# A change to a kernel

A Trainium2 kernel in Tile for eight cores. Each change is traced through the code before it is run; then its result is given, and at the end why.

## The inputs

From the reference program:

~~~python
D_MODEL = 1024
BATCH = 1
SEQ = 512
DEPTH = 2
N_META = 16
DN_HEADS = 4
DN_DK = 128
DN_DV = 128
DN_KEY = DN_HEADS * DN_DK
DN_VAL = DN_HEADS * DN_DV
CONV_W = 4
CHUNK = 64
SA_HEADS = 8
SA_DH = 64
SA_W = SA_HEADS * SA_DH
IDX_HEADS = 8
IDX_DH = 64
K_MAX = 256
Q_BLOCK = 128
ROPE_THETA = 10000.0
MIX_W = DN_VAL + SA_W
N_GROUPS = 4
EXP_PER_GROUP = 8
N_EXPERTS = N_GROUPS * EXP_PER_GROUP
TOP_K_IN_GROUP = 2
D_EXPERT = 256
DEEPNORM_ALPHA = (2.0 * DEPTH) ** 0.25
DEEPNORM_BETA = (8.0 * DEPTH) ** -0.25
SPLIT_SIZES = (DN_KEY, DN_KEY, DN_VAL, DN_VAL, DN_HEADS, DN_HEADS,
               SA_W, SA_W, SA_W, IDX_HEADS * IDX_DH, IDX_DH, IDX_HEADS)
SPLIT_POINTS = tuple(int(s) for s in np.cumsum(SPLIT_SIZES)[:-1])
D_IN_PROJ = int(sum(SPLIT_SIZES))
VALUE_COLS = (2, 8)
kernel_name = 'hybrid_deltanet_dsa_hmoe'
F32 = jnp.float32
_drawn_inputs = setup_float32
def setup_float32(seed: int = 0) -> dict:
    key = jax.random.key(0)
    ks = jax.random.split(key, 20)
    nrm = lambda k, shape, s: jax.random.normal(k, shape, F32) * s
    d_sc = D_MODEL ** -0.5
    col_scale = np.concatenate([np.full((s,), DEEPNORM_BETA if i in VALUE_COLS else 1.0, np.float32)
                                for i, s in enumerate(SPLIT_SIZES)])
    dt = jnp.exp(jax.random.uniform(ks[5], (DEPTH, DN_HEADS), F32, math.log(1e-3), math.log(1e-1)))
    return {
        'x': nrm(ks[0], (BATCH, SEQ, D_MODEL), 1.0),
        'meta_tokens': nrm(ks[1], (N_META, D_MODEL), 1.0),
        'w_in': nrm(ks[2], (DEPTH, D_MODEL, D_IN_PROJ), d_sc) * jnp.asarray(col_scale),
        'conv_w': nrm(ks[3], (DEPTH, CONV_W, 2 * DN_KEY + DN_VAL), CONV_W ** -0.5),
        'a_log': jnp.log(jax.random.uniform(ks[4], (DEPTH, DN_HEADS), F32, 1.0, 16.0)),
        'dt_bias': dt + jnp.log(-jnp.expm1(-dt)),
        'dn_norm_g': 1.0 + nrm(ks[6], (DEPTH, DN_DV), 0.02),
        'w_out': nrm(ks[7], (DEPTH, MIX_W, D_MODEL), MIX_W ** -0.5 * DEEPNORM_BETA),
        'ln1_g': 1.0 + nrm(ks[8], (DEPTH, D_MODEL), 0.02),
        'ln1_b': nrm(ks[9], (DEPTH, D_MODEL), 0.02),
        'w_grp': nrm(ks[10], (DEPTH, D_MODEL, N_GROUPS), d_sc),
        'b_grp': nrm(ks[11], (DEPTH, N_GROUPS), 0.01),
        'w_rtr': nrm(ks[12], (DEPTH, D_MODEL, N_EXPERTS), d_sc),
        'b_rtr': nrm(ks[13], (DEPTH, N_EXPERTS), 0.01),
        'w1': nrm(ks[14], (DEPTH, N_EXPERTS, D_MODEL, D_EXPERT), d_sc),
        'w3': nrm(ks[15], (DEPTH, N_EXPERTS, D_MODEL, D_EXPERT), d_sc),
        'w2': nrm(ks[16], (DEPTH, N_EXPERTS, D_EXPERT, D_MODEL), D_EXPERT ** -0.5 * DEEPNORM_BETA),
        'ln2_g': 1.0 + nrm(ks[17], (DEPTH, D_MODEL), 0.02),
        'ln2_b': nrm(ks[18], (DEPTH, D_MODEL), 0.02),
    }
def setup_float32(seed=0):
    import zlib
    import numpy as np
    out = dict(_drawn_inputs(seed))
    spreads = {}
    factors = {'dn_norm_g': 8.0, 'b_grp': 5.812, 'b_rtr': 6.286}
    for name, (base, spread) in spreads.items():
        noise = np.random.default_rng([zlib.crc32(name.encode()), seed]).standard_normal(out[name].shape)
        drawn = base * np.exp(spread * noise) if base else spread * noise
        out[name] = __import__('jax').numpy.asarray(drawn.astype(out[name].dtype))
    for name, factor in factors.items():
        out[name] = (out[name] * factor).astype(out[name].dtype)
    return out
def setup_inputs():
    return {k: jnp.asarray(v).astype(jnp.bfloat16) for k, v in setup_float32(0).items()}
~~~

## The kernel

This version passes the check below. Parts that the changes do not touch are left out, as marked.

~~~python
import numpy as np
import ml_dtypes
import concourse.bass as bass
from concourse import mybir
DBG = False
F32, F16, BF = mybir.dt.float32, mybir.dt.float16, mybir.dt.bfloat16
ACT = mybir.ActivationFunctionType
ALU = mybir.AluOpType
AX = mybir.AxisListType
L = 2
NT = 528
ALPHA = float((2.0 * L) ** 0.25)
NEG = -1e30
GROUPS = [list(range(8))]
OFF = 0
def input_shard_spec():
    e = ("core_a", "core_b", "hbm")
    return {
        "meta_tokens": (e, None),
        "w1": (None, e, None, None),
        "w3": (None, e, None, None),
        "w2": (None, e, None, None),
    }
def _tables():
    eye = np.eye(128)
# ... lines 26 to 51 left out
    f16 = np.concatenate([eye, perm, shift, hsum.reshape(128, 256), mk.reshape(128, 512), mkT.reshape(128, 512), cos, sin, np.tile(np.arange(64) - 1000 - OFF, (128, 1))], 1).astype(np.float16)
    triu = (r <= c).astype(np.float32)
    swap = np.zeros((128, 128), np.float32)
    swap[i, (i + 64) % 128] = 1.0
    f32 = np.concatenate([triu, triu, np.ones((128, 128)), swap, np.full((128, 10), -0.5)], 1).astype(np.float32)
    dm = np.concatenate([np.where(c > r, 0, NEG), np.where(c >= r, 0, NEG)], 1)
    cm = np.where(c <= r, 0, NEG)
    b16 = np.concatenate([eye, dm, cm], 1).astype(ml_dtypes.bfloat16)
# ... lines 60 to 74 left out
def kernel(tc, ins, outs):
    nc = tc.nc
    V, A, G, T, S = nc.vector, nc.scalar, nc.gpsimd, nc.tensor, nc.sync
# ... lines 78 to 80 left out
    def dbg(name, ap):
        if DBG:
            d = nc.dram_tensor("dbg_" + name, list(ap.shape), ap.dtype)
            G.dma_start(d[tuple(slice(None) for _ in ap.shape)], ap)
    from contextlib import ExitStack
    with ExitStack() as ctx:
        cst = ctx.enter_context(tc.sbuf_pool(name="cst", bufs=1))
# ... lines 88 to 90 left out
        s2 = ctx.enter_context(tc.sbuf_pool(name="s2", bufs=2))
        psA = ctx.enter_context(tc.psum_pool(name="psA", bufs=4))
        psm = ctx.enter_context(tc.psum_pool(name="psm", bufs=4))
        def sa(dt=F32):
            return psA.tile([128, 512 if dt == F32 else 1024], dt, tag="sa", name="sat")
        def sm(dt=F32):
            return psm.tile([128, 512 if dt == F32 else 1024], dt, tag="sm", name="smt")
        def after(a_, b_, sync=True):
            c = mybir.DependencyClass.Sync if sync else mybir.DependencyClass.NoSync
            tc.add_manual_dep(a_.ins, b_.ins.name, mybir.DependencyInfo(c, mybir.DependencyReason.DATA), reason="order")
        h = sb.tile([66, 1024], F32, name="h_own", tag="h", bufs=2)
        xn16 = sb.tile([66, 1024], F16, name="xn16", tag="xn16")
        hb = sb.tile([66, 1024], BF, name="hb", tag="h", bufs=2)
# ... lines 104 to 106 left out
        b16c = cst.tile([128, 512], BF, name="b16c")
        identb, dmask, cmask = b16c[:, 0:128], b16c[:, 128:384], b16c[:, 384:512]
        A.dma_start(identb, b16t[:, 0:128])
        A.dma_start(hb[64:66, :], ins["meta_tokens"][:, :])
        wi = wp.tile([128, 8, 584], BF, name="wi")
        S.dma_start(wi[:], ins["w_in"][0].rearrange("(p k) c -> p k c", k=8)[:, :, 3592:4176])
        hTo = s2.tile([128, 8, 66], F16, name="hTo")
# ... lines 114 to 118 left out
        c16 = cst.tile([128, 130], F16, name="c16")
        after(S.dma_start(c16[:], c16t[bass.ds(pid, 1)].rearrange("s p d -> (s p) d")), first)
        f16c = cst.tile([128, 3 * 128 + 256 + 1024 + 2 * NT + 64], F16, name="f16c")
        S.dma_start(f16c[:], f16t[:, :])
        ident, perm, shift = f16c[:, 0:128], f16c[:, 128:256], f16c[:, 256:384]
# ... lines 124 to 127 left out
        f32c = cst.tile([128, 522], F32, name="f32c")
        S.dma_start(f32c[:], f32t[:, :])
        triu2, triu, ones, swap, mhalf = f32c[:, 0:256], f32c[:, 0:128], f32c[:, 256:384], f32c[:, 384:512], f32c[:, 512:522]
        S.dma_start(b16c[:, 128:512], b16t[:, 128:512])
        coso, sino, selba = c16[:, 0:64], c16[:, 64:128], c16[:, 128:130]
        caus = cst.tile([128, 272], BF, name="caus")
        S.dma_start(caus[:], cbft[bass.ds(pid, 1)].rearrange("s p d -> (s p) d"))
        def load_small(l):
            cw = wp.tile([128, 3, 4], BF, name="cw")
# ... lines 137 to 139 left out
            with nc.allow_non_contiguous_dma(reason="small"):
# ... lines 141 to 143 left out
                hp = wp.tile([128, 4], BF, name="hp")
# ... lines 145 to 147 left out
                gb = wp.tile([128, 4, 8], BF, name="gb", bufs=2)
# ... lines 149 to 151 left out
        def load_win(l):
            wa = wp.tile([128, 8, 712], BF, name="wa")
# ... lines 154 to 156 left out
            else:
                wi_ = wp.tile([128, 8, 584], BF, name="wi")
# ... lines 159 to 162 left out
            def ld(eng, c0, n, src):
                eng.dma_start(wa[:, :, c0:c0 + n], wv[:, :, src])
# ... lines 165 to 172 left out
            cwf = wp.tile([128, 12], F32, name="cwf")
            V.tensor_copy(cwf[:], cw[:].rearrange("p a t -> p (a t)"))
            dg = wp.tile([128, 4, 384], F16, name="dg")
# ... lines 176 to 178 left out
            hpf = wp.tile([128, 4], F32, name="hpf")
            V.tensor_copy(hpf[:, 1:3], hp[:, 1:3])
            A.activation(hpf[:, 0:1], hp[:, 0:1], ACT.Exp)
            gbf = wp.tile([128, 4, 8], F32, name="gbf", bufs=2)
            V.tensor_copy(gbf[:], gb[:])
            return wa, wi_, dg, hpf, gbf
        def load_wo(l, dep=None):
            wo = wp.tile([128, 8, 1024], BF, name="wo")
# ... lines 187 to 190 left out
            wr = wp.tile([128, 8, 36], BF, name="wr")
            S.dma_start(wr[:, :, 0:4], ins["w_grp"][l].rearrange("(p k) c -> p k c", k=8))
            S.dma_start(wr[:, :, 4:36], ins["w_rtr"][l].rearrange("(p k) c -> p k c", k=8))
            br = wp.tile([1, 36], BF, name="br")
# ... lines 195 to 197 left out
        def load_moe(l, dep, free=0):
            w1 = wm.tile([128, 4, 8, 256], BF, name="w1")
            w3 = wm.tile([128, 4, 8, 256], BF, name="w3")
            w2 = wm.tile([128, 4, 2, 1024], BF, name="w2")
            for e in range(4):
                ds_ = [S.dma_start(w1[:, e], ins["w1"][l, e].rearrange("(p k) c -> p k c", k=8)),
                       S.dma_start(w3[:, e], ins["w3"][l, e].rearrange("(p k) c -> p k c", k=8)),
                       S.dma_start(w2[:, e], ins["w2"][l, e].rearrange("(f p) c -> p f c", p=128))]
                if e >= free:
                    for d in ds_:
                        after(d, dep)
            return w1, w3, w2
        def transpose_h(src, idn, dt):
            psv = sm(dt)[:, 0:1024].rearrange("p (k t) -> p k t", t=128)
            hv = src[:].rearrange("t (p k) -> t k p", k=8)
            for k in range(8):
                T.transpose(psv[:, k, 0:66], hv[:, k, :], idn[0:66, 0:66])
            return psv[:, :, 0:66]
        def bcast(hTo):
            hT = sb.tile([128, 8, 8, 66], F16, name="hT", tag="hT")
            with tc.collective(replica_groups=GROUPS, shared_outs=[hT[:]], sems=1) as cc:
                inc = cc.remote_dma_broadcast_einops(hT[:], hTo[:], remote_sem=cc.sems[0], repeat="R p k t -> S p R k t")
                trig = cc.last_trigger
                cc.wait_inc(cc.sems[0], inc, acquire=[hT[:]])
            return hT, trig
        xg = [sb.tile([128, 3 + NT], F16, name=f"xg{k}") for k in range(3)]
        for t in xg:
            V.memset(t[:, 0:3], 0.0)
        bd = sb.tile([128, 4, 128], F16, name="bd")
        V.memset(bd[:], 0.0)
        g5 = sb.tile([128, 5], F32, name="g5")
        Mv = sb.tile([128, 129], F32, name="Mv")
        V.memset(Mv[:, 0:1], 3e38)
        Mw = sb.tile([128, 129], F32, name="Mw")
        V.memset(Mw[:, 0:1], 3e38)
        snd32 = sb.tile([128, 5, 33], F32, name="snd")
        V.memset(snd32[:], 0.0)
        snd = snd32[:].bitcast(F16)
        sndS = sb.tile([128, 5, 64], F16, name="sndS")
        V.memset(sndS[:], 0.0)
        z5 = sb.tile([128, 5, 16], F32, name="z5")
        V.memset(z5[:], 0.0)
        cg = sb.tile([128, 5, 4], F32, name="cg")
        V.memset(cg[:], 0.0)
        lim = sb.tile([1, 8], F32, name="lim")
        for k in range(8):
            V.memset(lim[:, k:k + 1], 64.0 * (k + 1) - OFF)
        one16 = sb.tile([1, 66], F16, name="one16")
        V.memset(one16[:], 1.0)
        TN = [(0, 16)] + [(16 + 128 * j, 128) for j in range(4)]
        hT, htrig = bcast(hTo)
        nxt = load_win(0)
        for l in range(L):
            wa, wi, dg, hpf, gbf = nxt
            def proj(r, c0, m, al):
                pv = al()[:, 0:264].rearrange("p (R t) -> p R t", t=66)
                for k in range(8):
                    T.matmul(pv[0:m], wa[:, k, c0:c0 + m], hT[:, 4 * r:4 * r + 4, k, :], start=(k == 0), stop=(k == 7))
                return pv
            def evac(r, dst, pv, m, cp):
                x = dst[0:m, 16:NT].rearrange("p (j R t) -> p j R t", j=4, R=8)[:, :, 4 * r:4 * r + 4, :]
                cp(x, pv[0:m, :, 0:64].rearrange("p R (j t) -> p j R t", j=4))
                cp(dst[0:m, 8 * r:8 * r + 8].rearrange("p (R t) -> p R t", R=4), pv[0:m, :, 64:66])
            def pq(g, r):
                evac(r, xg[g][:, 3:3 + NT], proj(r, g * 128, 128, sm), 128, A.copy)
# ... lines 263 to 266 left out
            ik = s1.tile([128, NT], F16, name="ik", tag="x16", bufs=3)
# ... lines 268 to 273 left out
            iq = s1.tile([128, 256], F16, name="iq")
# ... lines 275 to 280 left out
            w4 = s1.tile([128, 4], F32, name="w4")
            V.tensor_copy(w4[0:64, :], pw[0:64, 0:8].rearrange("p (a b) -> p a b", b=2)[:, :, 0])
            V.tensor_copy(w4[64:128, :], pw[64:128, 0:8].rearrange("p (a b) -> p a b", b=2)[:, :, 1])
            x5 = s1.tile([128, NT], F16, name="x5", tag="x16", bufs=3)
            pq(0, 0)
            hsw = s1.tile([128, 4, 2, 128], F16, name="hsw")
            for p in range(4):
                V.tensor_scalar(hsw[:, p], hsum, w4[:, p:p + 1], None, op0=ALU.mult)
            def rope(x16, n, c, s, out, bc=1, e1=V):
                t1 = s2.tile([128, NT], F16, name="rt1", bufs=1)
                t2 = s2.tile([128, NT], F16, name="rt2", bufs=1)
                hf = n if bc > 1 else n // 2
                e1.tensor_tensor(t1[:, 0:n].rearrange("p (a b) -> p a b", a=bc), x16[:, 0:n].rearrange("p (a b) -> p a b", a=bc), c, op=ALU.mult)
                for r in range(n // hf):
                    ps = sa()
                    T.matmul(ps[:, 0:hf], perm, x16[:, r * hf:(r + 1) * hf], start=True, stop=True)
                    V.tensor_tensor(t2[:, r * hf:(r + 1) * hf].rearrange("p (a b) -> p a b", a=bc), ps[:, 0:hf].rearrange("p (a b) -> p a b", a=bc), s if bc > 1 else s[:, :, r * hf:(r + 1) * hf], op=ALU.mult)
                V.tensor_tensor(out, t1[:, 0:n], t2[:, 0:n], op=ALU.add)
            kir = s1.tile([128, NT], F16, name="kir")
            rope(ik, NT, cos.unsqueeze(1), sin.unsqueeze(1), kir[:])
            pq(0, 1)
            qir = s1.tile([128, 256], F16, name="qir")
# ... lines 303 to 307 left out
            rw = s1.tile([128, 4, NT], F16, name="rw", tag="mT")
# ... lines 309 to 322 left out
            sc = s1.tile([128, 272], F32, name="sc")
# ... lines 324 to 329 left out
            for i, (t0, n) in enumerate(TN):
                T.matmul(pba[0:n, 2 * i:2 * i + 2], x5[64:72, t0:t0 + n], selba[64:72, :], start=True, stop=True, tile_position=(64, 0))
            ba = s1.tile([128, 5, 2], F32, name="ba")
            V.tensor_copy(ba[:], pba[:, 0:10].rearrange("p (a b) -> p a b", b=2))
            sp = s1.tile([128, 8, 5], F32, name="sp")
            ax = ba[:, :, 1]
            after(A.activation(sp[:, 0], ax, ACT.Abs, bias=hpf[:, 1:2]), pre, sync=False)
            A.activation(sp[:, 1], sp[:, 0], ACT.Exp, scale=-1.0)
            lastln = A.activation(sp[:, 2], sp[:, 1], ACT.Ln, bias=1.0)
            after(A.activation(sp[:, 5], ba[:, :, 0], ACT.Exp, scale=-1.0), pre, sync=False)
            V.tensor_scalar(sp[:, 3], ax, hpf[:, 1:2], 0.0, op0=ALU.add, op1=ALU.max)
            V.tensor_tensor(sp[:, 4], sp[:, 3], sp[:, 2], op=ALU.add)
            V.memset(g5[:], 0.0)
            V.tensor_scalar(g5[:, 1:5], sp[:, 4, 1:5], hpf[:, 0:1], -1.0, op0=ALU.mult, op1=ALU.mult)
            V.tensor_scalar(g5[0:16, 0:1], sp[0:16, 4, 0:1], hpf[0:16, 0:1], -1.0, op0=ALU.mult, op1=ALU.mult)
            wk = [s1.tile([128, 272], F32, name=f"wk{k}") for k in range(2)]
# ... lines 346 to 352 left out
            sil = s1.tile([128, 5, 384], F16, name="sil")
            ss = s1.tile([128, 5, 2], F32, name="ss")
            V.memset(ss[:], 1.0)
            rs = s1.tile([128, 5, 6], F32, name="rs")
            for i, (t0, n) in enumerate(TN):
                ps = sm()
                for g in range(3):
                    for t in range(4):
                        T.matmul(ps[0:n, g * 128:(g + 1) * 128], xg[g][:, t0 + t:t0 + t + n], dg[:, t, g * 128:(g + 1) * 128], start=(t == 0), stop=(t == 3))
                th = s2.tile([128, 384], F32, name="th")
                lt = A.activation(th[0:n], ps[0:n, 0:384], ACT.Tanh, scale=0.5)
                V.scalar_tensor_tensor(sil[0:n, i], th[0:n], 1.0, ps[0:n, 0:384], op0=ALU.add, op1=ALU.mult)
                jk = s2.tile([128, 128], F16, name="jk")
                for g in range(2):
                    A.activation(jk[0:n], sil[0:n, i, g * 128:(g + 1) * 128], ACT.Square, accum_out=ss[0:n, i, g:g + 1])
                after(lt, lastln, sync=False)
            pg = sa()
            T.matmul(pg[:, 0:5], triu, g5[:], start=True, stop=True)
            T.matmul(pg[:, 8:13], ones, g5[:], start=True, stop=True)
            gc = s1.tile([128, 6, 5], F32, name="gc")
            V.tensor_copy(gc[:, 0], pg[:, 0:5])
            V.tensor_copy(gc[:, 5], pg[:, 8:13])
            V.tensor_scalar(gc[:, 1], gc[:, 0], -1.0, None, op0=ALU.mult)
            V.tensor_scalar(sp[:, 5], sp[:, 5], 1.0, None, op0=ALU.add)
            V.reciprocal(sp[:, 6], sp[:, 5])
            V.tensor_scalar(sp[:, 7], sp[:, 6], 0.5, None, op0=ALU.mult)
            A.activation(gc[:, 2], gc[:, 0], ACT.Exp)
            A.activation(gc[:, 3], gc[:, 5], ACT.Exp)
            V.tensor_tensor(gc[:, 5], gc[:, 5], gc[:, 0], op=ALU.subtract)
            ml = s1.tile([128, 5, 4], F32, name="ml")
            V.memset(ml[:, :, 0], 1.0)
            V.tensor_copy(ml[:, :, 1], sp[:, 6])
            V.tensor_tensor(ml[:, :, 2], sp[:, 6], gc[:, 2], op=ALU.mult)
            A.activation(ml[:, :, 3], gc[:, 5], ACT.Exp)
            pre2 = A.preload_act_table_set("natural_log_exp_and_others")
            after(pre2, lt, sync=False)
            V.tensor_scalar(ss[:], ss[:], 4e-6, None, op0=ALU.add)
            after(A.activation(ss[:], ss[:], ACT.Ln), pre2, sync=False)
            A.activation(ss[:], ss[:], ACT.Exp, scale=-0.5)
            V.tensor_tensor(rs[:, :, 0:4], ml[:], ss[:, :, 1:2].to_broadcast([128, 5, 4]), op=ALU.mult)
            lastrs = V.tensor_scalar(rs[:, :, 4:5], ss[:, :, 0:1], float(128 ** -0.5), None, op0=ALU.mult)
            DT = s1.tile([128, 5, 128], F32, name="DT")
            for i, (t0, n) in enumerate(TN):
                gb = s2.tile([128, 128], F32, name="gb")
                V.tensor_scalar(gb[0:n, 0:n], ones[0:n, 0:n], g5[0:n, i:i + 1], None, op0=ALU.mult)
                pd = sm()
                T.matmul(pd[0:n, 0:n], gb[0:n, 0:n], triu[0:n, 0:n], start=True, stop=False)
                T.matmul(pd[0:n, 0:n], identb[0:n, 0:n], dmask[0:n, 128:128 + n], start=False, stop=True)
                A.activation(DT[0:n, i, 0:n], pd[0:n, 0:n], ACT.Exp, bias=gc[0:n, 1, i:i + 1])
            x4 = s1.tile([128, NT], F16, name="x4", tag="x16", bufs=3)
            for r in range(2):
                evac(r, x4, proj(r, 384, 128, sa), 128, A.copy)
            xr = s1.tile([128, NT], F16, name="xr")
            rope(x4, NT, cos.unsqueeze(1), sin.unsqueeze(1), xr[:], e1=G)
            kT = s1.tile([64, NT], F16, name="kT")
# ... lines 408 to 414 left out
            v16 = s1.tile([128, 5, 64], F16, name="v16")
            A.copy(v16[0:16, 0, :], pvt[0:16, 0:64])
            A.copy(v16[:, 1:5, :], pvt[:, 64:320].rearrange("p (a b) -> p a b", a=4))
            cnt = [0]
            def ev(dst, src, mul=None):
                cnt[0] += 1
                if cnt[0] % 2:
                    if mul is None:
                        A.copy(dst, src)
                    else:
                        A.mul(dst, src, mul)
                elif mul is None:
                    V.tensor_copy(dst, src)
                else:
                    V.tensor_scalar(dst, src, mul, None, op0=ALU.mult)
            tT = s1.tile([128, 5, 3, 128], F16, name="tT")
            NA = s1.tile([128, 5, 2, 128], F16, name="NA")
            C = s1.tile([128, 5, 5, 128], F16, name="C")
            X0 = s1.tile([128, 5, 2, 128], F16, name="X0")
            kbg = s1.tile([128, 5, 128], F16, name="kbg")
            vb = s1.tile([128, 5, 64], F16, name="vb")
            for i in (1, 2, 3, 4, 0):
                n = TN[i][1]
                dgn = s2.tile([128, 2, 128], F16, name="dgn")
                V.tensor_scalar(dgn[0:n, 0, 0:n], ident[0:n, 0:n], rs[0:n, i, 1:2], None, op0=ALU.mult)
                A.mul(dgn[0:n, 1, 0:n], ident[0:n, 0:n], rs[0:n, i, 4:5])
                pt = sm()
                ptv = pt[:].rearrange("p (a b) -> p a b", a=4)
                T.matmul(ptv[:, 0, 0:n], sil[0:n, i, 128:256], ident[0:n, 0:n], start=True, stop=True)
                T.matmul(ptv[:, 1, 0:n], sil[0:n, i, 128:256], dgn[0:n, 0, 0:n], start=True, stop=True)
                T.matmul(ptv[:, 2, 0:n], sil[0:n, i, 0:128], dgn[0:n, 1, 0:n], start=True, stop=True)
                ev(tT[:, i, :, 0:n], ptv[:, 0:3, 0:n])
            for i in (1, 2, 3, 4, 0):
                n = TN[i][1]
                pk = sm()
                pkv = pk[:, 0:256].rearrange("p (a b) -> p a b", a=2)
                T.matmul(pkv[0:n, :, 0:n], tT[:, i, 0, 0:n], tT[:, i, 1:3, 0:n], start=True, stop=True)
                V.scalar_tensor_tensor(NA[0:n, i, :, 0:n], pkv[0:n, :, 0:n], rs[0:n, i, 0:1], DT[0:n, i, 0:n].unsqueeze(1).to_broadcast([n, 2, n]), op0=ALU.mult, op1=ALU.mult)
                pn = sm(F16)
                T.transpose(pn[0:n, 0:n], NA[0:n, i, 0, 0:n], ident[0:n, 0:n])
                nm = 4 if n == 128 else 1
# ... lines 456 to 458 left out
            for i in (1, 2, 3, 4, 0):
                n = TN[i][1]
                G.tensor_scalar(vb[0:n, i], sil[0:n, i, 256:320], sp[0:n, 7, i:i + 1], None, op0=ALU.mult)
                G.tensor_scalar(kbg[0:n, i], sil[0:n, i, 128:256], rs[0:n, i, 2:3], None, op0=ALU.mult)
# ... lines 463 to 465 left out
            thr = s1.tile([128, 2], F32, name="thr")
            mm = s1.tile([128, 129], F32, name="mm")
# ... lines 468 to 470 left out
            mrow = s1.tile([128, 272], BF, name="mrow")
            V.tensor_scalar(mrow[:], sc[:], thr[:, 1:2], NEG, op0=ALU.is_lt, op1=ALU.mult)
            Mk = s1.tile([128, 4, NT], BF, name="Mk", tag="mT")
# ... lines 474 to 484 left out
            P2 = s1.tile([128, 5, 2, 128], F16, name="P2")
# ... lines 486 to 495 left out
            for r in (1, 2):
                R_ = s1.tile([128, 5, 4, 128], F16, name=f"R{r}")
# ... lines 498 to 512 left out
            R3 = s1.tile([128, 5, 2, 128], F16, name="R3", tag="P2")
# ... lines 514 to 531 left out
            for m_ in range(1, 4):
                Y = s1.tile([128, 4, 128], F16, name="Y", tag="X0")
# ... lines 534 to 539 left out
                Xn = s1.tile([128, 5, 2, 128], F16, name="Xn", tag="R1" if m_ % 2 else "R2")
# ... lines 541 to 562 left out
            nwT = s1.tile([128, 4, 128], F16, name="nwT")
# ... lines 564 to 568 left out
            S32 = s1.tile([128, 64], F32, name="S32")
            S16 = s1.tile([128, 64], F16, name="S16")
            for i, (t0, n) in enumerate(TN):
# ... lines 572 to 575 left out
                vn = s2.tile([128, 2, 64], F16, name="vn")
                if i < 4:
                    V.tensor_scalar(vn[0:n, 1], pu[0:n, 0:64], rs[0:n, i, 3:4], None, op0=ALU.mult)
                A.copy(vn[0:n, 0], pu[0:n, 0:64])
                if i < 4:
                    pS = sm()
# ... lines 582 to 584 left out
                if i > 0:
                    T.matmul(po[0:n, 64:128], tT[:, i, 2, 0:n], S16[:], start=True, stop=True)
                if i < 4:
# ... lines 588 to 590 left out
                    else:
                        S32n = s2.tile([128, 64], F32, name="S32n")
                        S16 = s2.tile([128, 64], F16, name="S16n")
                        V.scalar_tensor_tensor(S16[:], S32[:], gc[:, 3, i:i + 1], pS[:, 0:64], op0=ALU.mult, op1=ALU.add)
                        if i < 3:
                            V.scalar_tensor_tensor(S32n[:], S32[:], gc[:, 3, i:i + 1], pS[:, 0:64], op0=ALU.mult, op1=ALU.add)
                        S32 = S32n
                ssf = snd32[:, :, 32:33]
                osb = s2.tile([128, 64], F32, name="osb")
                if i > 0:
                    A.copy(osb[0:n], po[0:n, 0:64])
                    V.scalar_tensor_tensor(osb[0:n], po[0:n, 64:128], gc[0:n, 2, i:i + 1], osb[0:n], op0=ALU.mult, op1=ALU.add)
                else:
                    V.tensor_copy(osb[0:n], po[0:n, 0:64])
                jk = s2.tile([128, 128], F16, name="jk")
                A.activation(jk[0:n, 0:64], osb[0:n], ACT.Square, accum_out=ssf[0:n, i, :])
                V.scalar_tensor_tensor(snd[0:n, i, 0:64], osb[0:n], 0.5, sil[0:n, i, 320:384], op0=ALU.mult, op1=ALU.mult)
            for i in (0, 4, 3, 2, 1):
                t0, n = TN[i]
                W = t0 + n
# ... lines 611 to 620 left out
                mx = s2.tile([128, 4], F32, name="mx")
# ... lines 622 to 625 left out
                pe = s2.tile([128, NT], F16, name="pe")
                sms = s2.tile([128, 4], F32, name="sms")
# ... lines 628 to 633 left out
                peT = s2.tile([128, 5, 128], F16, name="peT")
# ... lines 635 to 653 left out
            lnp = s1.tile([66, 4, 1024], BF, name="lnp")
            for k, nm in enumerate(("ln1_g", "ln1_b", "ln2_g", "ln2_b")):
                S.dma_start(lnp[:, k, :], ins[nm][l].partition_broadcast(66))
            wrg = s1.tile([128, 8, 36], F16, name="wrg")
            V.tensor_tensor(wrg[:], wr[:], gbf[:, 0, :].unsqueeze(2).to_broadcast([128, 8, 36]), op=ALU.mult)
            b16f = s1.tile([128, 8], F16, name="b16f")
# ... lines 660 to 663 left out
            brg = s1.tile([1, 36], F16, name="brg")
            V.tensor_tensor(brg[:], pbr[0:1, 0:36], br[:], op=ALU.add)
            rc32 = s1.tile([66, 8, 33], F32, name="rc")
            rc = rc32[:].bitcast(F16)
            rcS = s1.tile([66, 8, 64], F16, name="rcS")
# ... lines 669 to 675 left out
            m16 = s1.tile([66, 512], F16, name="m16")
            st = sb.tile([66, 16], F32, name="st")
# ... lines 678 to 683 left out
            mxT = s1.tile([128, 8, 66], F16, name="mxT")
# ... lines 685 to 697 left out
            def layernorm(hold, addp):
                x = s1.tile([66, 1024], F32, name="lnx")
                bs = s2.tile([66, 2, 6], F32, name="bs")
                for q in range(2):
                    cs = slice(q * 512, (q + 1) * 512)
                    V.scalar_tensor_tensor(x[:, cs], hold[:, cs], ALPHA, addp[q], op0=ALU.mult, op1=ALU.add)
                    V.bn_stats(bs[:, q, :], x[:, cs])
                mv = s2.tile([66, 5], F32, name="mv")
                V.bn_aggr(mv[:, 0:2], bs[:].rearrange("p a b -> p (a b)"))
                V.tensor_scalar(mv[:, 2:3], mv[:, 1:2], 1e-5, None, op0=ALU.add)
                G.tensor_tensor(mv[:, 3:4], mv[:, 2:3], mhalf[0:66, 0:1], op=ALU.pow)
                return x, mv
            def normalise(x, mv):
                V.tensor_scalar(mv[:, 4:5], mv[:, 0:1], mv[:, 3:4], -1.0, op0=ALU.mult, op1=ALU.mult)
                V.tensor_scalar(xn16[:, 0:512], x[:, 0:512], mv[:, 0:1], mv[:, 3:4], op0=ALU.subtract, op1=ALU.mult)
                return A.activation(xn16[:, 512:1024], x[:, 512:1024], ACT.Identity, scale=mv[:, 3:4], bias=mv[:, 4:5])
            def affine(x, mv, gk, out, dep=None):
                f_ = V.scalar_tensor_tensor(x[:], x[:], mv[:, 0:1], lnp[:, gk, :], op0=ALU.subtract, op1=ALU.mult)
                if dep is not None:
                    after(f_, dep, sync=False)
                V.scalar_tensor_tensor(out[:], x[:], mv[:, 3:4], lnp[:, gk + 1, :], op0=ALU.mult, op1=ALU.add)
            x_, mv_ = layernorm(h, [t[0:66] for t in pmm])
            normalise(x_, mv_)
            hTo = s2.tile([128, 8, 66], F16, name="hTo")
            V.tensor_copy(hTo[:], transpose_h(xn16, ident, F16))
            hall = s1.tile([128, 5, 1024], F16, name="hall", tag="hall")
            y = s1.tile([128, 5, 1024], F16, name="y", tag="y")
            with tc.collective(replica_groups=GROUPS, shared_outs=[hall[:], cg[:]], sems=2) as cc:
# ... lines 726 to 731 left out
                lg = sb.tile([66, 36], F32, name="lg")
                V.tensor_copy(lg[:], prt[0:66, 0:36])
                rt = sb.tile([66, 32], F32, name="rt")
# ... lines 735 to 738 left out
                el = sb.tile([66, 4, 8], F32, name="el")
# ... lines 740 to 743 left out
                ex = sb.tile([66, 32], F32, name="ex")
                A.activation(ex[:], elf, ACT.Exp, bias=rt[:, 12:13])
                cb = sb.tile([66, 2, 32], F32, name="cb")
# ... lines 747 to 754 left out
            h1 = sb.tile([66, 1024], F32, name="h1", tag="h", bufs=2)
# ... lines 756 to 759 left out
            TK = [128] * 4 + [16]
            m5 = s1.tile([128, 5, 4], F32, name="m5")
# ... lines 762 to 765 left out
            cg16 = s1.tile([128, 5, 4], F16, name="cg16")
# ... lines 767 to 769 left out
            mc = s1.tile([128, 6, 4], F32, name="mc")
# ... lines 771 to 776 left out
            r2 = s1.tile([128, 5, 4], F16, name="r2")
            V.scalar_tensor_tensor(r2[:], m5[:], -1001.0, prv[:, 0:5, :], op0=ALU.mult, op1=ALU.add)
            nx = s1.tile([1, 16], F32, name="nx")
            nxi = s1.tile([1, 2], mybir.dt.int32, name="nxi")
# ... lines 781 to 785 left out
            def moe_pass(first):
                Sel = s1.tile([128, 5, 4, 64], F16, name="Sel", tag="Sel")
                for j, n in enumerate(TK):
                    V.tensor_tensor(Sel[0:n, j], r2[0:n, j, :].unsqueeze(2).to_broadcast([n, 4, 64]), iota[0:n].unsqueeze(1).to_broadcast([n, 4, 64]), op=ALU.is_equal)
                xgT = s1.tile([128, 8, 256], F16, name="xgT", tag="xgT")
# ... lines 791 to 802 left out
                pw = psm.tile([128, 512], F32, tag="sm", name="smt")
# ... lines 804 to 806 left out
                wsl = s1.tile([128, 2], F32, name="wsl", tag="wsl")
                V.tensor_copy(wsl[0:64, :], pw[0:64, 0:12:6])
                V.tensor_copy(wsl[64:128, :], pw[64:128, 1:13:6])
                SelT = s1.tile([128, 2, NT], F16, name="SelT", tag="SelT")
# ... lines 811 to 819 left out
                hid = s1.tile([128, 4, 2, 64], F16, name="hid", tag="hid")
                yg = s1.tile([128, 2, 1024], F16, name="yg", tag="yg")
                for pr_ in range(2):
# ... lines 823 to 830 left out
                    th2 = s1.tile([128, 256], F32, name="th2", tag="th2", bufs=2)
                    A.activation(th2[:], ph_[:, 0:256], ACT.Tanh, scale=0.5)
                    t3 = s1.tile([128, 256], F32, name="t3", tag="t3", bufs=2)
                    V.scalar_tensor_tensor(t3[:], th2[:], 1.0, ph_[:, 0:256], op0=ALU.add, op1=ALU.mult)
                    V.scalar_tensor_tensor(hid[:, 2 * pr_:2 * pr_ + 2].rearrange("p a b c -> p (a b c)"), t3[:], 0.5, ph_[:, 256:512], op0=ALU.mult, op1=ALU.mult)
# ... lines 836 to 861 left out
            ys = s1.tile([66, 1024], F16, name="ys")
# ... lines 863 to 869 left out
            if l == 0:
                lastA = normalise(x_, mv_)
                hTo = s2.tile([128, 8, 66], F16, name="hTo")
                pv = transpose_h(xn16, ident, F16)
                ht_ = s2.tile([128, 8, 66], F16, name="ht_", bufs=1)
# ... lines 875 to 877 left out
                h2 = sb.tile([66, 1024], F32, name="h2", tag="h", bufs=2)
# ... lines 879 to 881 left out
            else:
                ho = sb.tile([66, 1024], BF, name="ho")
                affine(x_, mv_, 2, ho)
                fin = s1.tile([64, 8, 1024], BF, name="fin", tag="hall")
# ... lines 886 to 893 left out
~~~

## The check

Each version is built for the chip and then run in the instruction-level simulator with its race detector on. The run must end, and the outputs must be finite and agree with the reference within bounds. A version can fail by a data race, a semaphore race, a deadlock, NaN or inf, wrong values, a read of memory that it has not written, or a refusal by the build. The simulator fills memory that was never written with NaN and refuses most reads of bytes that still belong to an earlier tile. Tile gives a tile its slot at its first write; tiles of one tag take their slots in the order in which the code first writes them, while other ready work may be reordered; a deadlock over slots is found when the kernel is built.

## Change 1, to the kernel above

~~~diff
--- before.py
+++ after.py
@@ -53,7 +53,7 @@
     triu = (r <= c).astype(np.float32)
     swap = np.zeros((128, 128), np.float32)
     swap[i, (i + 64) % 128] = 1.0
-    f32 = np.concatenate([triu, triu, np.ones((128, 128)), swap, np.full((128, 10), -0.5)], 1).astype(np.float32)
+    f32 = np.concatenate([triu, triu, np.ones((128, 128)), swap, np.full((128, 10), -0.5), eye], 1).astype(np.float32)
     dm = np.concatenate([np.where(c > r, 0, NEG), np.where(c >= r, 0, NEG)], 1)
     cm = np.where(c <= r, 0, NEG)
     b16 = np.concatenate([eye, dm, cm], 1).astype(ml_dtypes.bfloat16)
@@ -125,9 +125,10 @@
         mk = f16c[:, 640:1152].rearrange("p (a m) -> p a m", a=4)
         mkT = f16c[:, 1152:1664].rearrange("p (a m) -> p a m", a=4)
         cos, sin, iota = f16c[:, 1664:1664 + NT], f16c[:, 1664 + NT:1664 + 2 * NT], f16c[:, 1664 + 2 * NT:1728 + 2 * NT]
-        f32c = cst.tile([128, 522], F32, name="f32c")
+        f32c = cst.tile([128, 650], F32, name="f32c")
         S.dma_start(f32c[:], f32t[:, :])
         triu2, triu, ones, swap, mhalf = f32c[:, 0:256], f32c[:, 0:128], f32c[:, 256:384], f32c[:, 384:512], f32c[:, 512:522]
+        id32 = f32c[:, 522:650]
         S.dma_start(b16c[:, 128:512], b16t[:, 128:512])
         coso, sino, selba = c16[:, 0:64], c16[:, 64:128], c16[:, 128:130]
         caus = cst.tile([128, 272], BF, name="caus")
@@ -329,19 +330,20 @@
             V.tensor_copy(pba[:, 0:10], z5[:].rearrange("p a b -> p (a b)")[:, 0:10])
             for i, (t0, n) in enumerate(TN):
                 T.matmul(pba[0:n, 2 * i:2 * i + 2], x5[64:72, t0:t0 + n], selba[64:72, :], start=True, stop=True, tile_position=(64, 0))
-            ba = s1.tile([128, 5, 2], F32, name="ba")
-            V.tensor_copy(ba[:], pba[:, 0:10].rearrange("p (a b) -> p a b", b=2))
-            sp = s1.tile([128, 8, 5], F32, name="sp")
-            ax = ba[:, :, 1]
-            after(A.activation(sp[:, 0], ax, ACT.Abs, bias=hpf[:, 1:2]), pre, sync=False)
+            un = s1.tile([128, 2, 5], F32, name="un")
+            pbv = pba[:, 0:10].rearrange("p (a b) -> p b a", b=2)
+            V.tensor_scalar(un[:, 0], pbv[:, 1], hpf[:, 1:2], None, op0=ALU.add)
+            V.tensor_scalar(un[:, 1], pbv[:, 0], -1.0, None, op0=ALU.mult)
+            sp = s1.tile([128, 4, 2, 5], F32, name="sp")
+            after(A.activation(sp[:, 0], un[:], ACT.Abs), pre, sync=False)
             A.activation(sp[:, 1], sp[:, 0], ACT.Exp, scale=-1.0)
-            lastln = A.activation(sp[:, 2], sp[:, 1], ACT.Ln, bias=1.0)
-            after(A.activation(sp[:, 5], ba[:, :, 0], ACT.Exp, scale=-1.0), pre, sync=False)
-            V.tensor_scalar(sp[:, 3], ax, hpf[:, 1:2], 0.0, op0=ALU.add, op1=ALU.max)
-            V.tensor_tensor(sp[:, 4], sp[:, 3], sp[:, 2], op=ALU.add)
+            A.activation(sp[:, 2], sp[:, 1], ACT.Ln, bias=1.0)
+            V.scalar_tensor_tensor(sp[:, 3], un[:], 0.0, sp[:, 2], op0=ALU.max, op1=ALU.add)
+            beta = s1.tile([128, 5], F32, name="beta")
+            lastln = A.activation(beta[:], sp[:, 3, 1], ACT.Exp, scale=-1.0)
             V.memset(g5[:], 0.0)
-            V.tensor_scalar(g5[:, 1:5], sp[:, 4, 1:5], hpf[:, 0:1], -1.0, op0=ALU.mult, op1=ALU.mult)
-            V.tensor_scalar(g5[0:16, 0:1], sp[0:16, 4, 0:1], hpf[0:16, 0:1], -1.0, op0=ALU.mult, op1=ALU.mult)
+            V.tensor_scalar(g5[:, 1:5], sp[:, 3, 0, 1:5], hpf[:, 0:1], -1.0, op0=ALU.mult, op1=ALU.mult)
+            V.tensor_scalar(g5[0:16, 0:1], sp[0:16, 3, 0, 0:1], hpf[0:16, 0:1], -1.0, op0=ALU.mult, op1=ALU.mult)
             wk = [s1.tile([128, 272], F32, name=f"wk{k}") for k in range(2)]
             cur = sc
             for r in range(16):
@@ -353,52 +355,46 @@
             sil = s1.tile([128, 5, 384], F16, name="sil")
             ss = s1.tile([128, 5, 2], F32, name="ss")
             V.memset(ss[:], 1.0)
-            rs = s1.tile([128, 5, 6], F32, name="rs")
             for i, (t0, n) in enumerate(TN):
                 ps = sm()
                 for g in range(3):
                     for t in range(4):
                         T.matmul(ps[0:n, g * 128:(g + 1) * 128], xg[g][:, t0 + t:t0 + t + n], dg[:, t, g * 128:(g + 1) * 128], start=(t == 0), stop=(t == 3))
-                th = s2.tile([128, 384], F32, name="th")
-                lt = A.activation(th[0:n], ps[0:n, 0:384], ACT.Tanh, scale=0.5)
-                V.scalar_tensor_tensor(sil[0:n, i], th[0:n], 1.0, ps[0:n, 0:384], op0=ALU.add, op1=ALU.mult)
+                lt = A.activation(sil[0:n, i], ps[0:n, 0:384], ACT.Silu)
+                after(lt, lastln, sync=False)
                 jk = s2.tile([128, 128], F16, name="jk")
-                for g in range(2):
-                    A.activation(jk[0:n], sil[0:n, i, g * 128:(g + 1) * 128], ACT.Square, accum_out=ss[0:n, i, g:g + 1])
-                after(lt, lastln, sync=False)
+                A.activation(jk[0:n], sil[0:n, i, 0:128], ACT.Square, accum_out=ss[0:n, i, 0:1])
+                jv = s2.tile([128, 128], F16, name="jv")
+                V.scalar_tensor_tensor(jv[0:n], sil[0:n, i, 128:256], 1.0, sil[0:n, i, 128:256], op0=ALU.mult, op1=ALU.mult, accum_out=ss[0:n, i, 1:2])
             pg = sa()
             T.matmul(pg[:, 0:5], triu, g5[:], start=True, stop=True)
             T.matmul(pg[:, 8:13], ones, g5[:], start=True, stop=True)
-            gc = s1.tile([128, 6, 5], F32, name="gc")
-            V.tensor_copy(gc[:, 0], pg[:, 0:5])
-            V.tensor_copy(gc[:, 5], pg[:, 8:13])
-            V.tensor_scalar(gc[:, 1], gc[:, 0], -1.0, None, op0=ALU.mult)
-            V.tensor_scalar(sp[:, 5], sp[:, 5], 1.0, None, op0=ALU.add)
-            V.reciprocal(sp[:, 6], sp[:, 5])
-            V.tensor_scalar(sp[:, 7], sp[:, 6], 0.5, None, op0=ALU.mult)
-            A.activation(gc[:, 2], gc[:, 0], ACT.Exp)
-            A.activation(gc[:, 3], gc[:, 5], ACT.Exp)
-            V.tensor_tensor(gc[:, 5], gc[:, 5], gc[:, 0], op=ALU.subtract)
-            ml = s1.tile([128, 5, 4], F32, name="ml")
-            V.memset(ml[:, :, 0], 1.0)
-            V.tensor_copy(ml[:, :, 1], sp[:, 6])
-            V.tensor_tensor(ml[:, :, 2], sp[:, 6], gc[:, 2], op=ALU.mult)
-            A.activation(ml[:, :, 3], gc[:, 5], ACT.Exp)
+            pgs = s1.tile([128, 16], F32, name="pgs")
+            V.tensor_copy(pgs[:], pg[:, 0:16])
+            gc, gl = pgs[:, 0:5], pgs[:, 8:13]
             pre2 = A.preload_act_table_set("natural_log_exp_and_others")
             after(pre2, lt, sync=False)
-            V.tensor_scalar(ss[:], ss[:], 4e-6, None, op0=ALU.add)
+            V.tensor_scalar(ss[:], ss[:], 1e-6, None, op0=ALU.add)
             after(A.activation(ss[:], ss[:], ACT.Ln), pre2, sync=False)
-            A.activation(ss[:], ss[:], ACT.Exp, scale=-0.5)
-            V.tensor_tensor(rs[:, :, 0:4], ml[:], ss[:, :, 1:2].to_broadcast([128, 5, 4]), op=ALU.mult)
-            lastrs = V.tensor_scalar(rs[:, :, 4:5], ss[:, :, 0:1], float(128 ** -0.5), None, op0=ALU.mult)
-            DT = s1.tile([128, 5, 128], F32, name="DT")
+            lh = s1.tile([128, 3, 5], F32, name="lh")
+            V.tensor_scalar(lh[:, 0:2], ss[:].rearrange("p a b -> p b a"), -0.5, None, op0=ALU.mult)
+            es = s1.tile([128, 4, 5], F32, name="es")
+            V.scalar_tensor_tensor(es[:, 1], lh[:, 0], float(-0.5 * np.log(128.0)), gc, op0=ALU.add, op1=ALU.add)
+            V.tensor_tensor(es[:, 0], lh[:, 1], sp[:, 3, 1], op=ALU.subtract)
+            V.tensor_tensor(es[:, 0], es[:, 0], gc, op=ALU.add)
+            V.tensor_tensor(lh[:, 2], lh[:, 1], gc, op=ALU.subtract)
+            V.tensor_tensor(es[:, 2], lh[:, 2], gl, op=ALU.add)
+            V.tensor_copy(es[:, 3], gl)
+            rs = s1.tile([128, 4, 5], F32, name="rs")
+            A.activation(rs[:], es[:], ACT.Exp)
+            DT = s1.tile([128, 5, 2, 128], F32, name="DT")
             for i, (t0, n) in enumerate(TN):
-                gb = s2.tile([128, 128], F32, name="gb")
-                V.tensor_scalar(gb[0:n, 0:n], ones[0:n, 0:n], g5[0:n, i:i + 1], None, op0=ALU.mult)
                 pd = sm()
-                T.matmul(pd[0:n, 0:n], gb[0:n, 0:n], triu[0:n, 0:n], start=True, stop=False)
-                T.matmul(pd[0:n, 0:n], identb[0:n, 0:n], dmask[0:n, 128:128 + n], start=False, stop=True)
-                A.activation(DT[0:n, i, 0:n], pd[0:n, 0:n], ACT.Exp, bias=gc[0:n, 1, i:i + 1])
+                pdv = pd[:, 0:256].rearrange("p (a b) -> p a b", a=2)
+                T.matmul(pdv[0:n, :, 0:n], identb[0:n, 0:n], dmask[0:n].rearrange("p (a b) -> p a b", a=2)[:, :, 0:n], start=True, stop=False, skip_group_check=True)
+                for q in range(2):
+                    T.matmul(pdv[0:n, q, 0:n], es[0:n, q, i:i + 1].to_broadcast([n, n]), id32[0:n, 0:n], start=False, stop=(q == 1), skip_group_check=True)
+                A.activation(DT[0:n, i, :, 0:n], pdv[0:n, :, 0:n], ACT.Exp, bias=lh[0:n, 2, i:i + 1])
             x4 = s1.tile([128, NT], F16, name="x4", tag="x16", bufs=3)
             for r in range(2):
                 evac(r, x4, proj(r, 384, 128, sa), 128, A.copy)
@@ -427,7 +423,7 @@
                     V.tensor_copy(dst, src)
                 else:
                     V.tensor_scalar(dst, src, mul, None, op0=ALU.mult)
-            tT = s1.tile([128, 5, 3, 128], F16, name="tT")
+            tT = s1.tile([128, 5, 2, 128], F16, name="tT")
             NA = s1.tile([128, 5, 2, 128], F16, name="NA")
             C = s1.tile([128, 5, 5, 128], F16, name="C")
             X0 = s1.tile([128, 5, 2, 128], F16, name="X0")
@@ -435,21 +431,16 @@
             vb = s1.tile([128, 5, 64], F16, name="vb")
             for i in (1, 2, 3, 4, 0):
                 n = TN[i][1]
-                dgn = s2.tile([128, 2, 128], F16, name="dgn")
-                V.tensor_scalar(dgn[0:n, 0, 0:n], ident[0:n, 0:n], rs[0:n, i, 1:2], None, op0=ALU.mult)
-                A.mul(dgn[0:n, 1, 0:n], ident[0:n, 0:n], rs[0:n, i, 4:5])
-                pt = sm()
-                ptv = pt[:].rearrange("p (a b) -> p a b", a=4)
-                T.matmul(ptv[:, 0, 0:n], sil[0:n, i, 128:256], ident[0:n, 0:n], start=True, stop=True)
-                T.matmul(ptv[:, 1, 0:n], sil[0:n, i, 128:256], dgn[0:n, 0, 0:n], start=True, stop=True)
-                T.matmul(ptv[:, 2, 0:n], sil[0:n, i, 0:128], dgn[0:n, 1, 0:n], start=True, stop=True)
-                ev(tT[:, i, :, 0:n], ptv[:, 0:3, 0:n])
+                ptv = sm(F16)[:, 0:256].rearrange("p (a b) -> p a b", a=2)
+                T.transpose(ptv[:, 0, 0:n], sil[0:n, i, 128:256], ident[0:n, 0:n])
+                T.transpose(ptv[:, 1, 0:n], sil[0:n, i, 0:128], ident[0:n, 0:n])
+                ev(tT[:, i, :, 0:n], ptv[:, :, 0:n])
             for i in (1, 2, 3, 4, 0):
                 n = TN[i][1]
                 pk = sm()
                 pkv = pk[:, 0:256].rearrange("p (a b) -> p a b", a=2)
-                T.matmul(pkv[0:n, :, 0:n], tT[:, i, 0, 0:n], tT[:, i, 1:3, 0:n], start=True, stop=True)
-                V.scalar_tensor_tensor(NA[0:n, i, :, 0:n], pkv[0:n, :, 0:n], rs[0:n, i, 0:1], DT[0:n, i, 0:n].unsqueeze(1).to_broadcast([n, 2, n]), op0=ALU.mult, op1=ALU.mult)
+                T.matmul(pkv[0:n, :, 0:n], tT[:, i, 0, 0:n], tT[:, i, :, 0:n], start=True, stop=True)
+                V.tensor_tensor(NA[0:n, i, :, 0:n], pkv[0:n, :, 0:n], DT[0:n, i, :, 0:n], op=ALU.mult)
                 pn = sm(F16)
                 T.transpose(pn[0:n, 0:n], NA[0:n, i, 0, 0:n], ident[0:n, 0:n])
                 nm = 4 if n == 128 else 1
@@ -458,8 +449,8 @@
                 G.tensor_tensor(X0[0:n, i, :, 0:n], C[0:n, i, 0:2, 0:n], ident[0:n, 0:n].unsqueeze(1).to_broadcast([n, 2, n]), op=ALU.add)
             for i in (1, 2, 3, 4, 0):
                 n = TN[i][1]
-                G.tensor_scalar(vb[0:n, i], sil[0:n, i, 256:320], sp[0:n, 7, i:i + 1], None, op0=ALU.mult)
-                G.tensor_scalar(kbg[0:n, i], sil[0:n, i, 128:256], rs[0:n, i, 2:3], None, op0=ALU.mult)
+                G.tensor_scalar(vb[0:n, i], sil[0:n, i, 256:320], beta[0:n, i:i + 1], None, op0=ALU.mult)
+                G.tensor_scalar(kbg[0:n, i], sil[0:n, i, 128:256], rs[0:n, 0, i:i + 1], None, op0=ALU.mult)
             psw = sa()
             T.matmul(psw[:, 0:128], swap, Mv[:, 1:129], start=True, stop=True)
             V.tensor_copy(Mw[:, 1:129], psw[:, 0:128])
@@ -575,7 +566,7 @@
                     T.matmul(pu[0:n, 0:64], nwT[:, i - 1], S16[:], start=False, stop=True)
                 vn = s2.tile([128, 2, 64], F16, name="vn")
                 if i < 4:
-                    V.tensor_scalar(vn[0:n, 1], pu[0:n, 0:64], rs[0:n, i, 3:4], None, op0=ALU.mult)
+                    V.tensor_scalar(vn[0:n, 1], pu[0:n, 0:64], rs[0:n, 2, i:i + 1], None, op0=ALU.mult)
                 A.copy(vn[0:n, 0], pu[0:n, 0:64])
                 if i < 4:
                     pS = sm()
@@ -583,7 +574,7 @@
                 po = sm()
                 T.matmul(po[0:n, 0:64], NA[0:n, i, 1, 0:n], vn[0:n, 0], start=True, stop=True)
                 if i > 0:
-                    T.matmul(po[0:n, 64:128], tT[:, i, 2, 0:n], S16[:], start=True, stop=True)
+                    T.matmul(po[0:n, 64:128], tT[:, i, 1, 0:n], S16[:], start=True, stop=True)
                 if i < 4:
                     if i == 0:
                         V.tensor_copy(S16[:], pS[:, 0:64])
@@ -591,20 +582,20 @@
                     else:
                         S32n = s2.tile([128, 64], F32, name="S32n")
                         S16 = s2.tile([128, 64], F16, name="S16n")
-                        V.scalar_tensor_tensor(S16[:], S32[:], gc[:, 3, i:i + 1], pS[:, 0:64], op0=ALU.mult, op1=ALU.add)
+                        V.scalar_tensor_tensor(S16[:], S32[:], rs[:, 3, i:i + 1], pS[:, 0:64], op0=ALU.mult, op1=ALU.add)
                         if i < 3:
-                            V.scalar_tensor_tensor(S32n[:], S32[:], gc[:, 3, i:i + 1], pS[:, 0:64], op0=ALU.mult, op1=ALU.add)
+                            V.scalar_tensor_tensor(S32n[:], S32[:], rs[:, 3, i:i + 1], pS[:, 0:64], op0=ALU.mult, op1=ALU.add)
                         S32 = S32n
                 ssf = snd32[:, :, 32:33]
                 osb = s2.tile([128, 64], F32, name="osb")
                 if i > 0:
                     A.copy(osb[0:n], po[0:n, 0:64])
-                    V.scalar_tensor_tensor(osb[0:n], po[0:n, 64:128], gc[0:n, 2, i:i + 1], osb[0:n], op0=ALU.mult, op1=ALU.add)
+                    V.scalar_tensor_tensor(osb[0:n], po[0:n, 64:128], rs[0:n, 1, i:i + 1], osb[0:n], op0=ALU.mult, op1=ALU.add)
                 else:
                     V.tensor_copy(osb[0:n], po[0:n, 0:64])
                 jk = s2.tile([128, 128], F16, name="jk")
                 A.activation(jk[0:n, 0:64], osb[0:n], ACT.Square, accum_out=ssf[0:n, i, :])
-                V.scalar_tensor_tensor(snd[0:n, i, 0:64], osb[0:n], 0.5, sil[0:n, i, 320:384], op0=ALU.mult, op1=ALU.mult)
+                V.tensor_tensor(snd[0:n, i, 0:64], osb[0:n], sil[0:n, i, 320:384], op=ALU.mult)
             for i in (0, 4, 3, 2, 1):
                 t0, n = TN[i]
                 W = t0 + n
@@ -829,10 +820,8 @@
                                 for k in range(8):
                                     T.matmul(phv[:, wi_, e2, f, :], w_[:, e, k, f * 128:(f + 1) * 128], xgT[:, k, e * 64:(e + 1) * 64], start=(k == 0), stop=(k == 7))
                     th2 = s1.tile([128, 256], F32, name="th2", tag="th2", bufs=2)
-                    A.activation(th2[:], ph_[:, 0:256], ACT.Tanh, scale=0.5)
-                    t3 = s1.tile([128, 256], F32, name="t3", tag="t3", bufs=2)
-                    V.scalar_tensor_tensor(t3[:], th2[:], 1.0, ph_[:, 0:256], op0=ALU.add, op1=ALU.mult)
-                    V.scalar_tensor_tensor(hid[:, 2 * pr_:2 * pr_ + 2].rearrange("p a b c -> p (a b c)"), t3[:], 0.5, ph_[:, 256:512], op0=ALU.mult, op1=ALU.mult)
+                    A.activation(th2[:], ph_[:, 0:256], ACT.Silu)
+                    V.tensor_tensor(hid[:, 2 * pr_:2 * pr_ + 2].rearrange("p a b c -> p (a b c)"), th2[:], ph_[:, 256:512], op=ALU.mult)
                 for pr_ in range(2):
                     py = [sa(), sa()]
                     for q in range(2):
~~~

### Trace

1. The hunks, in the diff's order.
 - `_tables`: appends `eye` to the `f32` table, going from 522 to 650 columns.
 - Constants: `f32c` grows to `[128, 650]`; `id32 = f32c[:, 522:650]` is new.
 - Gates: `ba` goes; `un`, `sp` as `[128,4,2,5]` and `beta` come. `lastln` becomes an Exp, and the `g5` reads move.
 - Conv loop: Tanh plus a Vector op become `ACT.Silu`; the key square sum moves to Vector (`jv`, `accum_out`).
 - Statistics: `gc[128,6,5]`, `ml` and old `rs` go. `pgs[128,16]`, `lh`, `es` and `rs[128,4,5]` come. `lastrs` goes.
 - Decay: `DT` becomes `[128,5,2,128]`, from a mask matmul and two broadcast matmuls in one `sm` bank.
 - `tT` drops to two planes, made by F16 transposes; `NA` becomes one multiply.
 - `vb`, `kbg`, `vn`, `S16`, `S32n` and `osb` read the new names; `snd` drops its 0.5.
 - MoE: Silu replaces Tanh; `t3` goes.

2. Table and `id32`. The old parts are 128+128+128+128+10 = 522 columns, so `eye` occupies 522..649. `S.dma_start(f32c[:], f32t[:, :])` writes all 650 if `f32t` takes the table's shape; the line creating it is left out. `id32` lies inside the tile that this DMA writes.

3. Gates. Are all rows of `pba` written before `un` reads them? `V.tensor_copy(pba[:, 0:10], z5[...])` covers all 128 partitions and columns 0..9, so tile 0's rows 16..127 are zero rather than unwritten. `pbv` has shape `[128,2,5]`; `pbv[:, 1]` is the decay input and `pbv[:, 0]` the beta input, as in `ba[:, :, 1]` and `ba[:, :, 0]`. `un[:,1]` = -b; `sp[:,3]` = max(u,0) + ln(1+exp(-|u|)), so plane 0 is softplus(a+bias) and plane 1 is softplus(-b). `beta = exp(-softplus(-b))` is the sigmoid. Each Vector read has one PSUM tensor input. `g5` reads `sp[:, 3, 0, ...]`, which is the old `sp[:, 4, ...]`.

4. Conv loop. Old `sil` was (tanh(x/2)+1)·x = 2·silu; the new one is silu. The compensations are 4e-6 to 1e-6, `sp[:,7]` (half of beta) to `beta`, and removal of the 0.5 in `snd`. Every printed reader agrees. First trip n=16, later trips n=128: `ss[0:n, i, 0:1]` comes from Scalar and `ss[0:n, i, 1:2]` from Vector; `V.memset(ss[:], 1.0)` covers the remaining rows. The reduction that `accum_out` of `scalar_tensor_tensor` performs is not shown; a sum is what the code intends. The Trainium skill does not say which reduction this form uses.

5. `pg`. It comes from `sa()`, a `[128,512]` F32 tile in one bank, tag "sa", four slots. Its writers are exactly two:
 `T.matmul(pg[:, 0:5], triu, g5[:], ...)` writes columns 0..4.
 `T.matmul(pg[:, 8:13], ones, g5[:], ...)` writes columns 8..12.
 The old readers were `pg[:, 0:5]` and `pg[:, 8:13]`, precisely those columns. The new reader is `V.tensor_copy(pgs[:], pg[:, 0:16])`. Who writes columns 5, 6, 7, 13, 14 and 15?

6. Could `start=True` fill them? On the Trainium skill's PSUM page, a first matmul of a group clears the has-written bits of the whole bank and leaves the data of bytes it does not write untouched. Six columns on 128 partitions therefore receive nothing under this tile. No memset or zero copy of `pg` stands between `pg = sa()` and the copy, unlike `pba`, which gets one from `z5`.

7. Could old contents make the read acceptable? Earlier users of the tag include `rope`, where `ps = sa()` is written on `ps[:, 0:hf]` with `hf` = 264 for `rope(ik, NT, ...)`. Bytes at columns 5..7 in such a slot still belong to that tile; a slot never used there holds NaN. The check refuses the former, and the latter is a read of memory never written. Neither depends on the schedule, because no order of instructions writes those columns for `pg`.

8. Does it matter that the values are unused? `gc, gl = pgs[:, 0:5], pgs[:, 8:13]` skip the bad columns, so outputs would not be altered by them. The fault is the read itself in `tensor_copy`, which the check tests at access.

9. Statistics and decay, briefly. `lh[:,0]` and `lh[:,1]` are -0.5·ln of the query and key sums. `es[:,0]` = lk - softplus(-b) + gc, `es[:,1]` = lq - 0.5·ln128 + gc, `es[:,2]` = lk - gc + gl, `es[:,3]` = gl. After Exp these match old `rs[...,2]`, old `rs[...,4]` times `gc[:,2]`, old `rs[...,3]` and old `gc[:,3]`. All planes of `es` and `lh` are written before they are read.

10. `pdv`. The mask matmul with `start=True` covers both planes, `[n,2,n]`, at most 256 columns. The two `start=False` matmuls each accumulate on a plane already written. The stationary operand is `es` broadcast over n columns, so the product with `id32` puts `es[c]` in column c of every row; bias `lh[:,2]` adds the row's lk - gc. Masked entries stay near -1e30 and Exp gives 0. For n=16 only rows 0..15 and columns 0..15 of each plane are used, on both sides.

11. `tT` and `NA`. Planes 0 and 1 are k and q; the matmul reads `tT[:, i, :, 0:n]` and the output read `tT[:, i, 1, 0:n]`. The transposes write F16 into an F16 PSUM tile with even n and 256-byte plane offsets, so pairs fill aligned words. `V.tensor_tensor` on `pkv` takes one PSUM and one SBUF input. Plane 0 now has a strict mask; the lines forming `C` are partly left out.

12. Space and names. `DT` adds 2560 bytes and `f32c` 512, `jv` 512; `th`, `gb` in `s2`, `dgn` and `t3` release more (3072, 1024, 1024 and 2048). Whether an omitted line still names `lastrs` or the old `gc` cannot be told. The MoE hunk writes all of `th2` before `V.tensor_tensor` reads it, with one PSUM input.

13. Weighing. The arithmetic of the rewritten gates closes. The certain fault is in step 5: the widened copy of `pg[:, 0:16]` reaches six columns that neither matmul writes, in layer 0, on every schedule. A build refusal over `accum_out` or an unseen name is only possible. The forecast is a refused read of unwritten or stale PSUM bytes at `V.tensor_copy(pgs[:], pg[:, 0:16])`.

Verdict before the run: it reads memory that it has not written, or goes out of bounds (chance of passing: 4 in 100).

### Result

The version read memory that it had not written, or went out of bounds.

~~~text
concourse.bass_interp.WorkerFailure: Worker process crashed during simulation: 1 (exit code 1), 2 (exit code 1), 3 (exit code 1), 4 (exit code 1), 5 (exit code 1), 6 (exit code 1), 7 (exit code 1), 8 (exit code 1)
Worker 1 raised RuntimeError: Attempt to read data for psum tensor sat_618 (id: 32) accessed memory that's potentially conflicting with
- sat_412 (line 95, id: 20)
(The other workers' errors are in this exception's `raised`, and on stderr.)
~~~

## Trying a fix

Step 5 found this fault. The message's `sat_618` is the `pg` tile, read by `V.tensor_copy(pgs[:], pg[:, 0:16])`; the older `sat_412` (line 95, the `return` in `sa`) owns bytes in its six unwritten columns. Copying only 0..4 and 8..12 supplies everything `gc` and `gl` need.

~~~diff
--- before.py
+++ after.py
@@ -371,5 +371,6 @@
             T.matmul(pg[:, 8:13], ones, g5[:], start=True, stop=True)
             pgs = s1.tile([128, 16], F32, name="pgs")
-            V.tensor_copy(pgs[:], pg[:, 0:16])
+            V.tensor_copy(pgs[:, 0:5], pg[:, 0:5])
+            V.tensor_copy(pgs[:, 8:13], pg[:, 8:13])
             gc, gl = pgs[:, 0:5], pgs[:, 8:13]
             pre2 = A.preload_act_table_set("natural_log_exp_and_others")
~~~

Both copies now read exactly what the two matmuls write on 128 partitions, and columns 5..7 and 13..15 of `pgs` have no reader. No tile grows. The risk is a fault after this read that the crash hid: the reduction behind `accum_out` in the key square sum, the mixed mask and F32 group in `pdv`, or a left-out reader of the former layout. The printed algebra closes, so a pass is likely. Chance of passing: 84 in 100.

The patched version passed the check.

The pass confirms that the gap columns were the fault and that no second one showed behind it. The patched version was not run on a chip. The patch cures the fault: it removes the read of the six columns and adds no order beyond what the second copy needs. It gives up the single merged copy, a small part of the change. The risks named in the forecast did not come up in this check.

## Why change 1 failed

The rule comes from the check: the simulator refuses most reads of bytes that still belong to an earlier tile, this copy's among them. A tile owns, for a reader, only what has been written under it, whether or not the values are used later. Before the change, two copies into `gc[:, 0]` and `gc[:, 5]` read exactly the columns that the two matmuls write. The message gives no instruction, but the repair changes only this copy and passes, so the tile it names is `pg`.

On a chip only the checker's objection remains: the copy would carry stale words into columns of `pgs` that `gc, gl = pgs[:, 0:5], pgs[:, 8:13]` never use. Not run on a chip.

The trace in hindsight. The forecast before the first run was right. Step 5 decided it, by setting the two matmuls' columns against the widened read; steps 6 and 7 followed the six columns to stale bytes of an earlier "sa" tile, which the message confirms. Step 8 rightly left the outputs out of it.

The sizes in step 12 hold: `jv` is `[128, 128]` F16 in `s2` with two buffers, 2 × 256 = 512, and `DT` grows by 5·128·4 = 2560. Step 9 is false as worded in "After Exp these match": the new sums of squares are a quarter of the old, so the first three planes come out at twice the old values. The halved `sil` makes up for it where they are used, as step 4 says of the other compensations; only the fourth plane equals its old value.

The passing patched version settles the open doubts of steps 4, 12 and 13 as far as this check goes: `accum_out` on `scalar_tensor_tensor`, the omitted names and the space all survived it. Step 2 rested on the omitted line that creates `f32t`.

To carry over. When several copies are merged into one wider copy, list the bytes that any instruction has written under that tile and check that the new read touches no gap between them, even if nobody uses the gap's values. A memset or a zero copy that fills the gap first, as `pba` gets from `z5`, also makes the wide read legal.
